# A change to a kernel

A Trainium2 kernel in raw Bass. Each change is traced through the code before it is run; then its result is given, and at the end why.

## The inputs

From the reference program:

~~~python
D_MODEL = 1024
BATCH = 1
SEQ = 256
DEPTH = 4
N_MIXERS = 3
ROPE_THETA = 500000.0
EPS = 1e-6
Q_BLOCK = 128
MASK_VALUE = -1e30
A_HEADS = 8
A_HEAD_DIM = D_MODEL // A_HEADS // 2
A_V_DIM = 2 * A_HEAD_DIM
A_ROT = A_HEAD_DIM // 4
B_HEADS = 16
B_Q_RANK = 384
B_KV_RANK = 256
B_NOPE = 64
B_ROPE = 32
B_V = 64
C_GROUPS = ((128, 1), (512, 4), (2048, 16))
C_HEADS = 16
C_HEAD_DIM = 64
C_ROT = C_HEAD_DIM // 4
C_BLOCK = 64
FFN_DIM = -(-8 * D_MODEL // (3 * 256)) * 256
N_A = (DEPTH + 2) // 3
N_B = (DEPTH + 1) // 3
N_C = DEPTH // 3
DEPTH_2 = 2
POOL_GROUPS = 4
POOL_GROUP_DIM = 64
POOL_WINDOWS = (2, 4, 8, 16)
D_POOL = POOL_GROUPS * POOL_GROUP_DIM
D_CONV = 256
CONV_WIDTH = 31
N_HEADS = 8
N_KV_HEADS = 2
HEAD_DIM = 64
D_ATTN = N_HEADS * HEAD_DIM
D_KV = N_KV_HEADS * HEAD_DIM
IDX_HEADS = 8
IDX_DIM = 64
TOPK_MAX = 256
ROPE_THETA_2 = 10000.0
N_BRANCH = 3
D_IN = sum(IN_SIZES)
D_FF = 2816
FFN_CONV_WIDTH = 3
LN_EPS = 1e-5
DEEPNORM_ALPHA = (2 * DEPTH_2) ** 0.25
def setup_inputs(seed=0):
    out = dict(first_inputs(seed))
    for name, value in second_inputs(seed + 1).items():
        if name != "x":
            out[name + "_2"] = value
    return out
def setup_inputs(seed=0):
    import zlib
    import numpy as np
    out = dict(_drawn_inputs(seed))
    spreads = {}
    factors = {'final_norm': 2.731,
     'a_subln': 2.762,
     'b_q_norm': 8.0,
     'b_kv_norm': 7.553,
     'b_in_2': 5.649,
     'conv_dw_b_2': 8.0,
     'conv_ln_g_2': 8.0,
     'conv_ln_b_2': 21.382,
     'ffn_dw_b_2': 6.285,
     'pool_scale_2': 4.004}
    for name, (base, spread) in spreads.items():
        noise = np.random.default_rng([zlib.crc32(name.encode()), seed]).standard_normal(out[name].shape)
        drawn = base * np.exp(spread * noise) if base else spread * noise
        out[name] = jnp.asarray(drawn.astype(out[name].dtype))
    for name, factor in factors.items():
        out[name] = (out[name] * factor).astype(out[name].dtype)
    return out
~~~

## The kernel

This version passes the check below. Parts that the changes do not touch are left out, as marked.

~~~python
import math
from contextlib import ExitStack
import numpy as np
import concourse.bass as bass
from concourse import mybir
F32 = mybir.dt.float32
F32R = mybir.dt.float32r
I32 = mybir.dt.int32
ALU = mybir.AluOpType
ACT = mybir.ActivationFunctionType
AX = mybir.AxisListType
P = 128
T = 256
NT = T // P
D = 1024
KT = D // P
FFN = 2816
# ... lines 18 to 24 left out
HD = 64
N_HEADS, N_KV, IDX_HEADS, TOPK = 8, 2, 8, 64
CONV_W, FCW = 31, 3
FF_2 = 2816
# ... lines 29 to 34 stand in the diff
           for kind, g in [("qk"[z], g) for g in range(C_GROUPS) for z in range(2)] + [("v", g) for g in range(C_GROUPS)]]
C_WO = 2 * len(C_UNITS)
# ... lines 37 to 48 left out
A_NORM_AT = {20: (0, 1), 25: (2,), 27: (3,)}
# ... lines 50 to 60 left out
M_UNITS = (["conv_a", "conv_g", "ki", "qi0", "qi1", "vw", "pool", "k", "q0", "q1"] + [("gate", g) for g in range(8)]
           + ["pool_out"] + [("gate", g) for g in range(8, 12)] + ["conv_out"])
M_TURNED = ("ki", "qi0", "qi1", "k", "q0", "q1")
M_ROT_AT = {6: 0, 8: 1, 10: 2, 16: 3, 18: 4, 20: 5}
M_IDX_AT = {11 + 2 * p: p for p in range(4)}
M_RESIDUAL = 3
# ... lines 67 to 74 stand in the diff
M_TURN_AT = {s + 2 + e: 2 * p + e for s, p in M_SCORES_AT.items() for e in range(2)}
M_VALUES_AT = {s + 4: p for s, p in M_SCORES_AT.items()}
SLOTS = 3
UNIT = 2048
# ... lines 79 to 84 left out
Z_POOL, Z_CONV, Z_Q, Z_K, Z_V, Z_QI, Z_KI, Z_WI, Z_GATE = 0, 256, 768, 1280, 1408, 1536, 2048, 2112, 2120
B_ROWS = ([(Z_POOL + P * i, P) for i in range(10)] + [(Z_K, HD), (Z_K + HD, HD)]
          + [(Z_QI + P * i, P) for i in range(4)] + [(Z_KI, HD)] + [(Z_GATE + P * i, P) for i in range(24)])
B_POOL, B_CONV, B_Q, B_K, B_QI, B_KI, B_GATE = 0, 2, 6, 10, 12, 16, 17
# ... lines 89 to 101 stand in the diff
        self.bank, self.free, self.done, self.step_done, self.step_free = bank, free, 0, 0, 0
class Unit:
    def __init__(self, index, loads, span=0, step_done=0):
        self.index, self.loads, self.slot = index, loads, index % SLOTS
        self.span, self.done, self.step_done = span, 0, step_done
    def at(self, i):
        u = Unit(self.index + i * self.span, self.loads)
        u.done = self.done + i * self.step_done
        return u
def build(nc, t, stages=99):
    with ExitStack() as ctx:
        def sb(name, shape, dt=F32, where=None):
            return (where or ctx).enter_context(nc.sbuf_tensor(name, shape, dt))
        def sem(name):
            return ctx.enter_context(nc.semaphore(name))
        raw = [sb(f"weights{s}", [P, UNIT]) for s in range(SLOTS)]
        w_hi = [sb(f"weights_hi{s}", [P, UNIT], F32R) for s in range(SLOTS)]
        w_lo = [sb(f"weights_lo{s}", [P, UNIT], F32R) for s in range(SLOTS)]
        xT = sb("xT", [P, KT, T])
        hT = sb("hT", [P, KT, T])
        lams = sb("lams", [P, 4])
        h_hi = sb("h_hi", [P, KT, T], F32R)
        h_lo = sb("h_lo", [P, KT, T], F32R)
        sq = sb("sq", [P, KT, T])
# ... lines 126 to 132 stand in the diff
        brow = sb("brow", [1, DEPTH_2, 136])
# ... lines 134 to 145 left out
        invf = sb("invf", [P, 1])
        wi = sb("wi", [P, 2, 8])
        m8 = sb("m8", [P, 8])
        idle = sb("idle", [P, 4])
        tiny = idle[:, 3:4]
        banks = [ctx.enter_context(nc.psum_tensor(f"bank{b}", [P, 512], F32)) for b in range(BANKS)]
        with ExitStack() as area:
            Q = sb("Q", [P, 6144], where=area)
            K = sb("K", [P, 6144], where=area)
            V = sb("V", [P, 6144], where=area)
# ... lines 156 to 193 left out
        rot = [rots[:, 2 * T * i:2 * T * (i + 1)] for i in range(2)]
        prow1 = hflat[:, 0:P]
# ... lines 196 to 231 left out
        tabd, inv_cnt = tab[:, 4:6, :], tab[:, 2:4, :]
# ... lines 233 to 242 stand in the diff
        rows_landed = sem("rows_landed")
        rows2_landed = sem("rows2_landed")
        consts_landed = sem("consts_landed")
# ... lines 246 to 258 left out
        squares_ready = sem("squares_ready")
        squares_added = sem("squares_added")
# ... lines 261 to 267 left out
        gains_landed = {"sq": sem("gains_landed_sq"), "Z": sem("gains_landed_z")}
# ... lines 269 to 337 left out
        def row_loads(part):
            out = []
            def add(at, src, c0=0, c1=P):
                n, done = src.shape[0], 0
                while done < n:
                    r = at + done
                    m = min(n - done, P - r % P)
                    dst = prow1 if r < P else prow2[:, r // P - 1, :]
                    if (r >= P) == part:
                        out.append((dst[r % P:r % P + m, c0:c1], src[done:done + m, :]))
                    done += m
            for name, rows in ROWS:
                a = t[name]
                if len(a.shape) == 1:
                    a = a.rearrange("(r n) -> r n", n=P)
                elif len(a.shape) == 2:
                    a = a.rearrange("l (r n) -> (l r) n", n=P)
                else:
                    a = a.rearrange("l c (r n) -> (l c r) n", n=P)
                add(ROW[name], a)
            for l in range(DEPTH_2):
                b, at = t["b_in_2"][l], ROW["b_in", l]
                for first, n, col in ((B_POOL, 10, Z_POOL), (B_QI, 4, Z_QI), (B_GATE, 24, Z_GATE)):
                    add(at + first, b[col:col + n * P].rearrange("(r n) -> r n", n=P))
                add(at + B_K, b[Z_K:Z_K + 2 * HD].rearrange("(r n) -> r n", n=P))
                for half in range(2):
                    k0 = Z_K + HD * (1 - half)
                    add(at + B_K + 1, b[k0:k0 + HD].rearrange("(r n) -> r n", n=HD), HD * half, HD * half + HD)
                    add(at + B_KI, b[Z_KI:Z_KI + HD].rearrange("(r n) -> r n", n=HD), HD * half, HD * half + HD)
            return out
        def rows_of(name, l):
            w = t[name] if l is None else t[name][l]
            return w.rearrange("(k p) n -> p k n", p=P)
        def view(width):
            return lambda slot: slot[:, 0:UNIT // width * width].rearrange("p (k n) -> p k n", n=width)
        def block_loads(name, l, n0, width=256, at=0, k=KT):
            w = rows_of(name, l)
            cols = slice(n0, n0 + width) if isinstance(n0, int) else bass.ds(n0, width)
# ... lines 376 to 382 left out
        def gate_loads(name, l, n0):
            w = rows_of(name, l)
            out = []
            for z in range(2):
                cols = slice(n0 + z * FFN, n0 + z * FFN + P) if isinstance(n0, int) else bass.ds(n0 + z * FFN, P)
# ... lines 388 to 394 left out
        units, items, total = [], {}, [0]
        @block.tensor
        def _(pe):
# ... lines 398 to 400 left out
            def count(s, n=1):
                tally[s.name] = tally.get(s.name, 0) + n
                return tally[s.name]
            def open_item(bank, released=True):
                if uses[bank]:
                    pe.wait_ge(bank_free[bank], uses[bank])
                uses[bank] += released
                return Item(bank, uses[bank])
            def close(ins, *what):
                n_done[0] += 1
                ins.then_inc(pe_done, 1)
                for w in what:
                    w.done = n_done[0]
            def next_unit(loads):
# ... lines 415 to 421 stand in the diff
                    u = Unit(total[0] + j, lambda r, j=j: loads(r, j), span=n, step_done=per)
# ... lines 423 to 425 left out
            def parts(u, width):
                return view(width)(w_hi[u.slot]), view(width)(w_lo[u.slot])
            def product(out, a, b, first, last):
                for n, (x, y) in enumerate(((a[0], b[0]), (a[0], b[1]), (a[1], b[0]))):
# ... lines 430 to 437 stand in the diff
                    for m, (o, c) in enumerate(zip(outs, cols)):
                        mm = product(o, [x[:, j, c:c + P] for x in w], s, j == 0 and m == 0, j == k - 1)
                return mm
            def halves(bank):
                return [banks[bank][:, 0:T], banks[bank][:, T:2 * T]]
# ... lines 443 to 448 left out
            def stats(bank, col, src, ts):
                for tt in range(NT):
                    for n, j in enumerate(ts):
                        mm = nc.tensor.matmul(banks[bank][:, col + tt:col + tt + 1], src[:, j, tt * P:(tt + 1) * P],
                                              ones[:, 0:1], start=(n == 0), stop=(n == len(ts) - 1))
                return mm
            def spread(bank, at, col, rs=rs):
                for tt in range(NT):
                    mm = nc.tensor.matmul(banks[bank][:, at + tt * P:at + (tt + 1) * P],
                                          rs[:, col + tt:col + tt + 1].to_broadcast([P, P]), ident[:],
                                          start=True, stop=True)
# ... lines 460 to 465 stand in the diff
                    x = open_item(j)
                    for kk in range(2):
                        for tt in range(NT):
                            mm = nc.tensor.transpose(banks[j][:, kk * T + tt * P:kk * T + (tt + 1) * P],
# ... lines 470 to 483 stand in the diff
                for j in range(0, ROW_TILES - 1, 4):
                    r = open_item(j // 4)
                    for jj in range(j, min(j + 4, ROW_TILES - 1)):
                        n = min(P, N_ROWS - (jj + 1) * P)
                        mm = nc.tensor.transpose(banks[r.bank][:, (jj - j) * P:(jj - j) * P + n], prow2[0:n, jj, :],
                                                 ident[0:n, 0:n])
                    close(mm, r)
# ... lines 491 to 507 stand in the diff
                    pe.wait_ge(rs_ready, count(rs_ready))
                    b = open_item(7)
                    close(spread(7, 0, 0), b)
                    items[norm[0]].append(b)
# ... lines 512 to 520 left out
            def residual_to_banks():
                for tt in range(NT):
                    for half in range(2):
                        x = open_item(2 * tt + half)
                        for kk in range(4):
                            nc.tensor.matmul(banks[x.bank][:, kk * P:(kk + 1) * P], xT[:, 4 * half + kk, tt * P:(tt + 1) * P],
# ... lines 527 to 535 stand in the diff
                out = None
                def step(u, n, first, last, at=None):
# ... lines 538 to 680 left out
            def attn_a(i):
# ... lines 682 to 716 left out
                def turn_back(pair):
                    pe.wait_ge(head_scaled, count(head_scaled))
                    if pair and A_OUT_BANK[pair - 1] == A_OUT_BANK[pair]:
                        pe.wait_ge(h_ready, gate + KT + pair)
# ... lines 721 to 725 left out
                def between(t):
# ... lines 727 to 734 left out
                    if t == A_WO:
                        pe.wait_ge(h_ready, gate + KT + 2)
                for n, (kind, pair) in enumerate(A_UNITS):
                    u = next_unit(block_loads("a_w_qkv", l, 1024 * "qkv".index(kind) + 256 * pair))
                    w = parts(u, 256)
# ... lines 740 to 746 stand in the diff
                        elif n:
                            mm = tiles([halves(x.bank)[half]], w, (half * P,), h)
# ... lines 749 to 762 left out
            def attn_b(i):
                gate = count(h_ready, KT) - KT
# ... lines 765 to 899 left out
            def attn_c(i):
# ... lines 901 to 903 left out
                S, TT, O = {}, {}, []
# ... lines 905 to 1000 left out
            def mix(l):
# ... lines 1002 to 1086 left out
                        TT[2 * p + e].used = n_done[0]
                def between(t):
# ... lines 1089 to 1095 stand in the diff
                    if t == M_POOLMIX:
                        pool_weights()
                    if t in M_CLN_AT:
                        conv_norm(M_CLN_AT[t])
# ... lines 1100 to 1171 left out
            for kind, arg in phases():
                if kind == "start":
# ... lines 1174 to 1182 stand in the diff
                    attn_b(arg)
                elif kind == "C":
                    attn_c(arg)
# ... lines 1186 to 1199 left out
        def _(sp):
            sp.dma_start(xrows, t["x"][0].rearrange("(t p) n -> p t n", p=P)).then_inc(x_landed, 16)
            def load(u, loads):
                for dst, src in loads:
                    sp.dma_start(dst(raw[u.slot]), src).then_inc(landed[u.slot], 16)
# ... lines 1205 to 1207 left out
            for l in range(DEPTH_2):
                head, body, tail = items[("ffn2", l), "up"]
                gains_at[head[0][0].index] = "Z", "ln1_g_2", "ln1_b_2", l
                gains_at[tail[0][0].index] = "sq", "ln2_g_2", "ln2_b_2", l
# ... lines 1212 to 1231 stand in the diff
                            sp.dma_start(final_gain, vector_row("final_norm", None)).then_inc(gains_landed[where], 16)
                        for z, name in enumerate((g, b)):
                            sp.dma_start(gains[where][:, z, :], vector_row(name, l)).then_inc(gains_landed[where], 16)
# ... lines 1235 to 1237 left out
                first, last = u.rounds
                with sp.Fori(first, last) as i:
                    for b in body:
                        sp.wait_ge(lo_ready, i * b.span + (b.index + 1 - SLOTS))
# ... lines 1242 to 1244 left out
            for q in range(2 * NT):
                tt, half = q // 2, slice(512 * (q % 2), 512 * (q % 2) + 512)
                sp.wait_ge(out_ready, q + 1)
                sp.dma_start(out[:, tt, half], x_t[:, tt, half]).then_inc(out_stored, 16)
            sp.wait_ge(out_stored, 16 * 2 * NT)
        @block.gpsimd
        def _(pool):
            gp = nc.gpsimd
            gp.memset(ones[:], 1.0).then_inc(ident_ready, 1)
            gp.memset(ident[:], 0.0).then_inc(ident_ready, 1)
# ... lines 1255 to 1260 left out
            def split_hidden():
                def step(j, at, n, i=None):
                    k = tiles_before + n + 1
                    pool.wait_ge(product_ready, k if i is None else i * 3 + k)
                    gp.tensor_copy(hid_hi[:, at], hT[:, j, :]).then_inc(hid_step, 1)
                    pool.wait_ge(hid_step, k if i is None else i * 3 + k)
                    gp.tensor_tensor(hid_lo[:, at], hT[:, j, :], hid_hi[:, at].bitcast(F32),
                                     ALU.subtract).then_inc(hidden_ready, 1)
# ... lines 1269 to 1274 left out
            def residual(l):
                pool.wait_ge(pe_done, items["ln1_g_2", "ln1_b_2", KT * l][3].done)
# ... lines 1277 to 1281 left out
            added = [0, 0, 0]
            def add_squares():
                pool.wait_ge(squares_ready, added[0])
                pool.wait_ge(h_ready, added[1])
                gp.tensor_tensor(sq[:, 0:4, :], sq[:, 0:4, :], sq[:, 4:8, :], ALU.add).then_inc(squares_added, 1)
                pool.wait_ge(squares_added, added[2] + 1)
                gp.tensor_tensor(sq[:, 0:2, :], sq[:, 0:2, :], sq[:, 2:4, :], ALU.add).then_inc(squares_added, 1)
                added[2] += 2
            for kind, arg in phases():
# ... lines 1291 to 1297 stand in the diff
                if kind == "B":
# ... lines 1299 to 1302 left out
                if kind == "second":
# ... lines 1304 to 1306 left out
                    for dst, src in row_loads(1):
                        pool.dma_start(dst, src).then_inc(rows2_landed, 16)
# ... lines 1309 to 1339 left out
        def _(act):
            tally = {}
            fn = nc.scalar.activation
            def count(s, n=1):
                tally[s.name] = tally.get(s.name, 0) + n
                return tally[s.name]
            def done(x, i=None):
                act.wait_ge(pe_done, x.done if i is None else i * x.step_done + x.done)
            def freed(x):
                act.wait_ge(bank_free[x.bank], x.free)
            def free(ins, x):
                ins.then_inc(bank_free[x.bank], 1)
# ... lines 1352 to 1370 stand in the diff
                            refill(u, i)
                elif loop:
                    for u in [u.at(i) for i in (1, 2) for u in loop]:
                        refill(u)
                for u in tail:
# ... lines 1376 to 1382 stand in the diff
                fn(tabd[:, 0, :], scr, ACT.Sin, scale=-1.0, bias=eps[:, 2:3]).then_inc(sines_ready, 1)
            def rms(source, at, ordered):
                freed(items["start"][1])
                for j, x in enumerate(source):
                    freed(x)
# ... lines 1388 to 1400 stand in the diff
            def whole_deviation(x, n, e, out):
# ... lines 1402 to 1408 left out
            norm = [None]
# ... lines 1410 to 1566 left out
            def attn_c(i):
                us, xs = items[i, "units"], items[i, "x"]
                S, TT, O = items[i, "S"], items[i, "T"], items[i, "O"]
# ... lines 1570 to 1587 left out
                for n in range(len(C_UNITS) + 4):
                    for half in range(2):
# ... lines 1590 to 1611 left out
                        if t_ in C_VALUES_AT and C_VALUES_AT[t_] % 2:
# ... lines 1613 to 1615 left out
                            nc.scalar.copy(out, pair_of(O[g]).rearrange("p m (c u) -> p m c u", c=4)).then_inc(hi_part, 1)
# ... lines 1617 to 1624 left out
            def ffn(tag, before):
                head, body, tail = items[tag, "up"]
                def step(j, n, u, x, i=None):
                    if i is not None or n:
                        refill(u, i)
                    act.wait_ge(bank_free[x.bank], x.free if i is None else i + x.free)
# ... lines 1631 to 1635 left out
                for j, (u, x) in enumerate(head):
                    step(j, j, u, x)
                with act.Fori(1, 7) as i:
                    for j, (u, x) in enumerate(body):
# ... lines 1640 to 1646 stand in the diff
                        done(x)
# ... lines 1648 to 1660 left out
                if not last:
                    for k in range(KT):
# ... lines 1663 to 1666 left out
                        nc.scalar.copy(h_hi[:, k, :], hT[:, k, :]).then_inc(hi_part, 1)
                if late:
                    refill(late.pop())
            def mix(l):
# ... lines 1671 to 1679 left out
                def evict(kind):
# ... lines 1681 to 1692 left out
                    elif kind in M_TURNED:
# ... lines 1694 to 1696 left out
                        offset(lambda m: pre[x.pre][:, m * T:(m + 1) * T], x, (B_KI, B_QI, B_QI + 2, B_K, B_Q, B_Q + 2)[k],
                               tiles=2 if k else 1, scale=-HD ** -0.5 if kind in ("q0", "q1") else 1.0)
# ... lines 1699 to 1761 left out
            def ffn2(tag, l, before):
                head, body, tail = items[tag, "up"]
                w, b = ROW["ffn_dw_w_2"] + l * FCW * 44 + 2 * 44, ROW["ffn_dw_b_2"] + l * 44
                def step(n, j, u, x, i=None):
# ... lines 1766 to 1768 left out
                    act.wait_ge(hidden_ready, k if i is None else i * 3 + k)
# ... lines 1770 to 1775 left out
                    act.wait_ge(bank_free[x.bank], x.free if i is None else i + x.free)
# ... lines 1777 to 1784 left out
                refills((tag, "down"), True)
            source = [items["start"][0]]
            n_ffn = 0
            for kind, arg in phases():
# ... lines 1789 to 1796 stand in the diff
                    norm[0] = arg
                elif kind in "ABC":
                    (attn_a if kind == "A" else attn_b if kind == "B" else attn_c)(arg)
                    source[0] = items[arg, "wo"]
# ... lines 1801 to 1812 left out
        def _(dve):
# ... lines 1814 to 1817 left out
            def count(s, n=1):
                tally[s.name] = tally.get(s.name, 0) + n
                return tally[s.name]
            def done(x, i=None):
                dve.wait_ge(pe_done, x.done if i is None else i * x.step_done + x.done)
            def freed(x, i=None):
                dve.wait_ge(bank_free[x.bank], x.free if i is None else i * x.step_free + x.free)
            def free(ins, x):
                ins.then_inc(bank_free[x.bank], 1)
# ... lines 1827 to 1830 left out
                    dve.wait_ge(dve_step, steps[0] - behind)
# ... lines 1832 to 1849 stand in the diff
                            refill(u, i)
                elif loop:
                    for u in [u.at(i) for i in (1, 2) for u in loop]:
                        refill(u)
                for u in tail:
                    refill(u)
            def start():
# ... lines 1857 to 1861 left out
                for a in (0, HD):
# ... lines 1863 to 1879 stand in the diff
                    ins = v_.tensor_tensor(lamp[:, 2 * n:2 * n + 2, :], lamv[:, 4 * n:4 * n + 2, :],
# ... lines 1881 to 1890 left out
                dve.wait_ge(consts_landed, 16 * 3)
# ... lines 1892 to 1894 left out
            def second():
                dve.wait_ge(consts_landed, 16 * 5)
                dve.wait_ge(pos_landed, 16)
                v_.tensor_copy(ang, pos_i).then_inc(area_free, 1)
                dve.wait_ge(area_free, 1)
                link(v_.tensor_scalar(ang, ang, invf[:, 0:1], None, ALU.mult))
                link(v_.tensor_scalar(turns, ang, 1.0 / (2 * math.pi), MAGIC, ALU.mult, ALU.add))
                link(v_.tensor_scalar(turns, turns, -MAGIC, None, ALU.add))
                for part in TWO_PI:
                    link(v_.scalar_tensor_tensor(ang, turns, -part, ang, ALU.mult, ALU.add))
                link(v_.tensor_scalar(red, ang, PI_IN, -PI_IN, ALU.min, ALU.max))
                v_.tensor_scalar(turns, red, -1.0, None, ALU.mult).then_inc(angles_ready, 1)
                dve.wait_ge(angles_ready, 1)
                v_.tensor_tensor(scr, turns, red, ALU.max).then_inc(angles_ready, 1)
# ... lines 1909 to 1930 left out
            def rms(tag, at, kind):
                ordered = by_class if kind == "C" else lambda x, natural: x
                for j in range(5):
                    if j < 4:
                        add_pair(j)
                    if j:
                        for k in (2 * j - 2, 2 * j - 1):
                            dve.wait_ge(hi_part, count(hi_part))
# ... lines 1939 to 1949 stand in the diff
                freed(items[norm[0]][0])
                v_.reciprocal(rs[:, 0:2], std[:, 0:2]).then_inc(rs_ready, 1)
            def spread_out(dst, table=None):
                b = items[norm[0]][1]
# ... lines 1954 to 2161 left out
            def attn_c(i):
                us, xs = items[i, "units"], items[i, "x"]
                S, TT, O = items[i, "S"], items[i, "T"], items[i, "O"]
# ... lines 2165 to 2181 left out
                for n in range(len(C_UNITS) + 4):
                    for half in range(2):
                        t_ = 2 * n + half
                        if half == 0 and n:
# ... lines 2186 to 2190 left out
                            for r in (0, 1, 2) if n == 3 else (n - 1,):
                                if n > 2 and r < len(C_UNITS) and C_UNITS[r][1] != "v":
                                    quad, kind, g = C_UNITS[r]
                                    dst = (qC if kind == "q" else kC)[:, quad % 2, g, :, :]
# ... lines 2195 to 2205 left out
                        if t_ in C_VALUES_AT and C_VALUES_AT[t_] % 2:
                            g = C_VALUES_AT[t_] // 2
                            dve.wait_ge(hi_part, count(hi_part))
                            hi, lo = (x[:, 2 * g:2 * g + 2, :].rearrange("p m (u c) -> p m c u", c=4) for x in (o_hi, o_lo))
                            src = banks[O[g].bank][:].rearrange("p (m c u) -> p m c u", m=2, c=4)
# ... lines 2211 to 2213 left out
            def ffn(tag, before):
                head, body, tail = items[tag, "up"]
                g0 = count(gate_ready, FT) - FT
                def step(j, n, u, x, i=None):
# ... lines 2218 to 2224 left out
                    dve.wait_ge(gate_ready, k if i is None else i * 3 + k)
                    k = before + n + 1
                    dve.wait_ge(hidden_ready, k if i is None else i * 3 + k)
# ... lines 2228 to 2231 left out
                for j, (u, x) in enumerate(head):
                    step(j, j, u, x)
                with dve.Fori(1, 7) as i:
                    for j, (u, x) in enumerate(body):
# ... lines 2236 to 2242 stand in the diff
                    dve.wait_ge(gains_landed["sq"], 48)
                else:
# ... lines 2245 to 2262 left out
                            v_.scalar_tensor_tensor(y_g[:, tt, c], x_t[:, tt, c], nmean[:, tt:tt + 1], gains["sq"][:, 0, c],
                                                    ALU.add, ALU.mult).then_inc(y_ready, 1)
# ... lines 2265 to 2271 left out
                            v_.scalar_tensor_tensor(x_t[:, tt, c], y_g[:, tt, c], rs[:, tt:tt + 1], gains["sq"][:, 1, c],
                                                    ALU.mult, ALU.add).then_inc(out_ready, 1)
# ... lines 2274 to 2442 left out
                        rotate(k, it[M_TURNED[k]], it["rot"][k], dsts[k], tabd[:, 0, :], tabd[:, 1, :], tiles=2 if k else 1)
# ... lines 2444 to 2497 left out
            def ffn2(tag, l, before):
                head, body, tail = items[tag, "up"]
# ... lines 2500 to 2503 left out
                def step(n, j, u, x, i=None):
# ... lines 2505 to 2515 left out
                    for m, tile in ((0, 0), (1, 22)):
                        o, b = pre[j][:, m * T:(m + 1) * T], banks[x.bank][:, m * T:(m + 1) * T]
                        at = chain0 + 2 * n + m + 1
                        dve.wait_ge(dve_step, at if i is None else i * 6 + at)
# ... lines 2520 to 2522 left out
                def make(j, n, i):
                    at = g0 + n + 1
                    dve.wait_ge(gate_ready, at if i is None else i * 3 + at)
                    at = before + n + 1
                    dve.wait_ge(hidden_ready, at if i is None else i * 3 + at)
# ... lines 2528 to 2538 left out
                source[:] = items[tag, "down"], ALPHA
            n_ffn = 0
            for kind, arg in phases():
                if kind == "start":
# ... lines 2543 to 2550 stand in the diff
                elif kind == "A":
                    attn_a(arg)
                elif kind == "B":
                    attn_b(arg)
# ... lines 2555 to 2574 left out
def constants():
    f = np.float32
    def rope(rot_dim):
        pos = np.arange(T, dtype=f)
        inv = (f(500000.0) ** (-np.arange(0, rot_dim, 2, dtype=f) / f(rot_dim))).astype(f)
        ang = (pos[:, None] * inv[None, :]).astype(f)
# ... lines 2581 to 2599 left out
    tab = np.stack([ca, sa, cb, sb_, ca[:, order], sa[:, order]], 1)
    rotm = np.stack([swap((0, 64), 8), swap((64,), 16), swap((0, 64), 32)], 1)
# ... lines 2602 to 2610 left out
    invf = f(10000.0) ** (-np.arange(32, dtype=f) / f(32))
    return {"c_tab": tab, "c_rotm": rotm, "c_cmask": cmask.reshape(P, NT * 4 * P), "c_inv_cnt": cnt,
            "c_invf": np.tile(invf.astype(f), 4)[:, None]}
# ... lines 2614 to 2632 left out
~~~

## The check

Each version is built for the chip and then run in the instruction-level simulator with its race detector on. The run must end, and the outputs must be finite and agree with the reference within bounds. A version can fail by a data race, a semaphore race, a deadlock, NaN or inf, wrong values, a read of memory that it has not written, or a refusal by the build. The simulator fills memory that was never written with NaN and refuses most reads of bytes that still belong to an earlier tile.

## Change 1, to the kernel above

~~~diff
--- before.py
+++ after.py
@@ -29,6 +29,9 @@
 POOL_WINDOWS = (2, 4, 8, 16)
 FILL, TAKEN, NEG = -3.0e38, float(np.float32(-3.3e38)), -1.0e30
 ROTATED_BEFORE_C = 16
+ADDED_BY_DVE = ((0, "attn_norm", 0), (1, "attn_norm", KT))
+ANGLES_IN = 2
+WARM = 8, 10
 SWAP_8 = [*range(8, 16), *range(8), *range(16, 32)]
 SWAP_16 = [*range(16, 32), *range(16)]
 C_UNITS = [(quad, kind, g) for quad in range(4)
@@ -67,8 +70,8 @@
 M_TAPS = {**{t: 5 for t in range(4, 11)}, **{t: 2 for t in range(11, 20)}, **{t: 3 for t in range(20, 23)}}
 M_POOLS, M_POOLMIX, M_POOLSPLIT = 15, 22, 23
 M_SEARCH = range(22, 31)
-M_CLN_AT = {24: 0, 26: 1, 28: 2, 30: 3}
-M_CLN_SPLIT = 32
+M_CLN_AT = {26: 0, 28: 1, 30: 2, 32: 3}
+M_CLN_SPLIT = 34
 M_SIGMOID_TO = 4
 M_SCORES_AT = {32: 0, 35: 1, 38: 2, 41: 3}
 M_SCALE_AT = {s + 1: p for s, p in M_SCORES_AT.items()}
@@ -89,13 +92,15 @@
 def row_starts():
     at, n = {}, 0
     for name, rows in ROWS:
+        if name == "ln_in_g_2":
+            first, n = n, P
         at[name] = n
         n += rows
     for l in range(DEPTH_2):
         at["b_in", l] = n
         n += len(B_ROWS)
-    return at, n
-ROW, N_ROWS = row_starts()
+    return at, first, n
+ROW, N_FIRST, N_ROWS = row_starts()
 ROW_TILES = -(-N_ROWS // P)
 class Item:
     def __init__(self, bank, free):
@@ -126,7 +131,7 @@
         pres = sb("pres", [P, 6 * T])
         rots = sb("rots", [P, 4 * T])
         tab = sb("tab", [P, 6, T])
-        rotm = sb("rotm", [P, 3, P])
+        rotm = sb("rotm", [P, P])
         ident = sb("ident", [P, P])
         ones = sb("ones", [P, P])
         pcol = sb("pcol", [P, ROW_TILES * P])
@@ -233,10 +238,13 @@
         relu = [hflat[:, 0:512], hflat[:, 512:1024]]
         expoMT = [Z[:, 0:512], Z[:, 512:1024]]
         pos_i = tab[:, 4, :].bitcast(I32)
-        ang, turns, scr, red = (K[:, 1024 + T * i:1024 + T * (i + 1)] for i in range(4))
+        ang, turns, scr, red = (V[:, 4096 + T * i:4096 + T * (i + 1)] for i in range(4))
         pe_done = sem("pe_done")
         bank_free = [sem(f"bank_free{b}") for b in range(BANKS)]
         landed = [sem(f"weights_landed{s}") for s in range(SLOTS)]
+        half_landed = sem("half_landed")
+        half_hi = sem("half_hi")
+        half_lo = sem("half_lo")
         hi_ready = sem("hi_ready")
         lo_ready = sem("lo_ready")
         x_landed = sem("x_landed")
@@ -415,7 +423,10 @@
                 u = Unit(total[0], loads)
                 total[0] += 1
                 units.append(u)
-                pe.wait_ge(lo_ready, u.index + 1)
+                if u.index:
+                    pe.wait_ge(lo_ready, u.index + 1)
+                else:
+                    pe.wait_ge(half_lo, 1)
                 return u
             def loop_units(loads, n, rounds, per):
                 for j in range(n):
@@ -430,8 +441,10 @@
                     mm = nc.tensor.matmul(out, x, y, start=(first and n == 0), stop=(last and n == 2),
                                           skip_group_check=True)
                 return mm
-            def tiles(outs, w, cols, src, k=KT, gate=None):
+            def tiles(outs, w, cols, src, k=KT, gate=None, halved=False):
                 for j in range(k):
+                    if halved and j == k // 2:
+                        pe.wait_ge(lo_ready, 1)
                     if gate is not None:
                         pe.wait_ge(h_ready, gate + j + 1)
                     s = [x[:, j, :] for x in src]
@@ -460,6 +473,14 @@
                 return mm
             def start():
                 pe.wait_ge(ident_ready, 3)
+                x = open_item(7)
+                for n in range(WARM[0]):
+                    mm = nc.tensor.matmul(banks[7][:, 0:P], ident[:], ones[:], start=True, stop=True)
+                close(mm, x)
+                items["warm"] = [x]
+                pe.wait_ge(rows_landed, 16 * len(row_loads(0)))
+                r = open_item(4)
+                close(nc.tensor.transpose(banks[4][:, 0:N_FIRST], prow1[0:N_FIRST, :], ident[0:N_FIRST, 0:N_FIRST]), r)
                 pe.wait_ge(x_landed, 16)
                 xs = []
                 for j in range(4):
@@ -470,14 +491,16 @@
                                                      xrows[:, tt, (2 * j + kk) * P:(2 * j + kk + 1) * P], ident[:])
                     close(mm, x)
                     xs.append(x)
-                pe.wait_ge(rows_landed, 16 * len(row_loads(0)))
-                r = open_item(4)
-                close(nc.tensor.transpose(banks[4][:, 0:P], prow1, ident[:]), r)
                 items["start"] = xs, r
                 for b in (5, 6):
                     x = open_item(b)
                     close(nc.tensor.matmul(banks[b][:, 0:P], ident[:], ident[:], start=True, stop=True), x)
                     items["idle", b] = x
+                x = open_item(7)
+                for n in range(WARM[1]):
+                    mm = nc.tensor.matmul(banks[7][:, 0:P], ident[:], ones[:], start=True, stop=True)
+                close(mm, x)
+                items["warm"].append(x)
             def rows2():
                 pe.wait_ge(rows2_landed, 16 * len(row_loads(1)))
                 out = []
@@ -491,17 +514,11 @@
                     out.append(r)
                 items["rows2"] = out
             norm = [None]
-            items["summed"] = []
             def norm_sums():
                 if norm[0]:
-                    if norm[0] in items["summed"]:
-                        pe.wait_ge(squares_added, count(squares_added, 2))
-                        tiles_left = range(2)
-                    else:
-                        pe.wait_ge(squares_ready, count(squares_ready, 4))
-                        tiles_left = range(KT)
+                    pe.wait_ge(squares_added, count(squares_added, 2))
                     s = open_item(7)
-                    close(stats(7, 0, sq, tiles_left), s)
+                    close(stats(7, 0, sq, range(2)), s)
                     items[norm[0]] = [s]
             def norm_spread():
                 if norm[0]:
@@ -527,9 +544,9 @@
                                              ident[:], start=(kk == 0), stop=False, skip_group_check=True)
                         token_items.append(x)
             token_items = []
-            def rotation(r, x, m, n=2 * T, lo=0, hi=P, i=None):
+            def rotation(r, x, n=2 * T, lo=0, hi=P, i=None):
                 pe.wait_ge(bank_free[x.bank], x.free if i is None else i * x.step_free + x.free)
-                close(nc.tensor.matmul(banks[r.bank][lo:hi, 0:n], rotm[lo:hi, m, lo:hi],
+                close(nc.tensor.matmul(banks[r.bank][lo:hi, 0:n], rotm[lo:hi, lo:hi],
                                        pre[x.pre][lo:hi, 0:n], start=True, stop=True), r)
             def deep(name, l, n_units, src, tag, bank0, ready, looped=False, between=None):
                 head, loop, tail = [], [], []
@@ -740,7 +757,7 @@
                     x = open_item(n % 2)
                     x.pre = n % 3
                     if n == 0:
-                        close(tiles(halves(x.bank), w, (0, P), h, gate=gate), x, u)
+                        close(tiles(halves(x.bank), w, (0, P), h, gate=gate, halved=i == 0), x, u)
                     for half in range(2):
                         if kind == "v":
                             mm = token_major(halves(x.bank)[half], w, slice(0, 256), half)
@@ -1089,7 +1106,7 @@
                     if t in M_ROT_AT:
                         k = M_ROT_AT[t]
                         r = open_item(2 + k % 2)
-                        rotation(r, it[M_TURNED[k]], 2, n=2 * T if k else T)
+                        rotation(r, it[M_TURNED[k]], n=2 * T if k else T)
                         rr.append(r)
                     if t in M_IDX_AT:
                         index_scores(M_IDX_AT[t])
@@ -1174,9 +1191,7 @@
                     start()
                 elif kind == "rms":
                     norm[0] = arg
-                    if arg[1] == "ffn_norm" or arg[0] % 3 != 1 and arg[0]:
-                        items["summed"].append(arg)
-                        count(squares_ready, 4)
+                    count(squares_ready, 4)
                 elif kind == "A":
                     attn_a(arg)
                 elif kind == "B":
@@ -1212,20 +1227,23 @@
             n = 0
             while n < len(units):
                 u = units[n]
-                if n == 1:
-                    sp.wait_ge(rows_landed, 16 * len(row_loads(0)))
-                    for dst, name in ((tab, "c_tab"), (rotm, "c_rotm"), (invf, "c_invf")):
-                        sp.dma_start(dst[:], t[name]).then_inc(consts_landed, 16)
+                if n == SLOTS:
+                    for dst, src in ((tab, t["c_tab"]), (rotm, t["c_rotm"][:, 2, :]), (invf, t["c_invf"])):
+                        sp.dma_start(dst[:], src).then_inc(consts_landed, 16)
                     for v, name in enumerate(("a_lambda_q1", "a_lambda_k1", "a_lambda_q2", "a_lambda_k2")):
                         for l in range(2):
                             sp.dma_start(lamv[:, 2 * v + l, :], t[name][l:l + 1, :].to_broadcast([P, HD])).then_inc(lam_landed, 16)
-                if n == 2:
                     for (a, b, col) in ((0, P, Z_V), (P, P + 8, Z_WI)):
                         sp.dma_start(brow[0:1, :, a:b], t["b_in_2"][:, col:col + b - a].unsqueeze(0)).then_inc(consts_landed, 16)
                 if not u.span:
                     if u.index >= SLOTS:
                         sp.wait_ge(lo_ready, u.index + 1 - SLOTS)
-                    load(u, u.loads)
+                    if u.index:
+                        load(u, u.loads)
+                    else:
+                        w = rows_of("a_w_qkv", 0)
+                        for a, b, landing in ((0, 4, half_landed), (4, 6, landed[0]), (6, 8, landed[0])):
+                            sp.dma_start(view(256)(raw[0])[:, a:b, :], w[:, a:b, 0:256]).then_inc(landing, 16)
                     if u.index in gains_at:
                         where, g, b, l = gains_at[u.index]
                         if l is None:
@@ -1291,7 +1309,9 @@
                 if kind == "rms":
                     added[0] += 4
                     added[1] += KT
-                    if arg in items["summed"]:
+                    if arg in ADDED_BY_DVE:
+                        added[2] += 2
+                    else:
                         add_squares()
                 if kind == "A":
                     added[1] += 4
@@ -1352,19 +1372,29 @@
             def round_unit(slot, nth, i=None, step=0):
                 act.wait_ge(landed[slot], 32 * nth if i is None else i * (32 * step) + 32 * nth)
                 nc.scalar.copy(w_hi[slot][:], raw[slot][:]).then_inc(hi_ready, 1)
+            def round_first(half):
+                at = slice(half * UNIT // 2, (half + 1) * UNIT // 2)
+                if half == 0:
+                    act.wait_ge(half_landed, 16)
+                    nc.scalar.copy(w_hi[0][:, at], raw[0][:, at]).then_inc(half_hi, 1)
+                else:
+                    act.wait_ge(landed[0], 32)
+                    nc.scalar.copy(w_hi[0][:, at], raw[0][:, at]).then_inc(hi_ready, 1)
             def refill(u, i=None):
                 if i is None and u.index + SLOTS >= total[0]:
                     return
                 done(u, i)
                 round_unit(u.slot, u.index // SLOTS + 2, i, u.span // SLOTS)
             late = []
-            def refills(tag, hold=False):
+            def refills(tag, hold=False, behind_first=None):
                 head, loop, tail = items[tag, "units"]
                 if hold:
                     late.append((tail or head)[-1])
                     head, tail = (head, tail[:-1]) if tail else (head[:-1], tail)
                 for u in head:
                     refill(u)
+                    if behind_first and u is head[0]:
+                        behind_first()
                 if loop and loop[-1].at(2).index + SLOTS < total[0]:
                     with act.Fori(1, 3) as i:
                         for u in loop:
@@ -1376,7 +1406,10 @@
                     refill(u)
             for dst, src in row_loads(0):
                 act.dma_start(dst, src).then_inc(rows_landed, 16)
-            round_unit(0, 1)
+            x = items["start"][0][1]
+            done(x)
+            free(nc.scalar.copy(xT[:, 2:4, :], banks[x.bank][:].rearrange("p (m n) -> p m n", m=2)), x)
+            round_first(0)
             def second():
                 act.wait_ge(angles_ready, 2)
                 fn(tabd[:, 1, :], red, ACT.Sin)
@@ -1388,13 +1421,16 @@
                     for k in (2 * j, 2 * j + 1):
                         fn(ordered(h_hi[:, k, :], False), ordered(xT[:, k, :], True), ACT.Identity,
                            scale=pcol[:, at + k:at + k + 1], bias=eps[:, 3:4]).then_inc(hi_part, 1)
+                    if j == 1 and not late:
+                        round_first(1)
+                if not late:
+                    round_unit(1, 1)
                 for j in range(4):
                     s = slice(2 * j, 2 * j + 2)
                     fn(ordered(sq[:, s, :], False), ordered(xT[:, s, :], True), ACT.Square).then_inc(squares_ready, 1)
                 if late:
                     refill(late.pop())
                 else:
-                    round_unit(1, 1)
                     round_unit(2, 1)
             def norm_deviation():
                 deviation(items[norm[0]][0], ((0, 2, D),))
@@ -1640,7 +1676,7 @@
                         step(j, j, u, x, i)
                 for u, x in tail:
                     step(0, FT - 1, u, x)
-                refills((tag, "down"), True)
+                refills((tag, "down"), True, second if tag[1] == ANGLES_IN else None)
             def ln(tag, source, last):
                 if tag[0] == "ln_in_g_2":
                     for q, x in enumerate(source):
@@ -1789,8 +1825,6 @@
                 if kind == "lambda":
                     act.wait_ge(lam_sums, 1)
                     fn(lame[:], lams[:], ACT.Exp).then_inc(lam_exps, 1)
-                elif kind == "second":
-                    second()
                 elif kind == "rms":
                     c = arg[1] == "attn_norm" and arg[0] % 3 == 2
                     rms(source[0], ROW[arg[1]] + arg[2], by_class if c else lambda x, natural: x)
@@ -1832,18 +1866,34 @@
             def rest(slot, nth, i=None, step=0):
                 dve.wait_ge(hi_ready, nth if i is None else i * step + nth)
                 v_.tensor_tensor(w_lo[slot][:], raw[slot][:], w_hi[slot][:].bitcast(F32), ALU.subtract).then_inc(lo_ready, 1)
+            def rest_first(half):
+                at = slice(half * UNIT // 2, (half + 1) * UNIT // 2)
+                if half == 0:
+                    dve.wait_ge(half_hi, 1)
+                    v_.tensor_tensor(w_lo[0][:, at], raw[0][:, at], w_hi[0][:, at].bitcast(F32), ALU.subtract).then_inc(half_lo, 1)
+                else:
+                    dve.wait_ge(hi_ready, 1)
+                    v_.tensor_tensor(w_lo[0][:, at], raw[0][:, at], w_hi[0][:, at].bitcast(F32), ALU.subtract).then_inc(lo_ready, 1)
+            def add_squares():
+                n = count(squares_added, 2) - 1
+                dve.wait_ge(squares_ready, count(squares_ready, 4))
+                v_.tensor_tensor(sq[:, 0:4, :], sq[:, 0:4, :], sq[:, 4:8, :], ALU.add).then_inc(squares_added, 1)
+                dve.wait_ge(squares_added, n)
+                v_.tensor_tensor(sq[:, 0:2, :], sq[:, 0:2, :], sq[:, 2:4, :], ALU.add).then_inc(squares_added, 1)
             def refill(u, i=None):
                 if i is None and u.index + SLOTS >= total[0]:
                     return
                 rest(u.slot, u.index + SLOTS + 1, i, u.span)
             late = []
-            def refills(tag, hold=False):
+            def refills(tag, hold=False, behind_first=None):
                 head, loop, tail = items[tag, "units"]
                 if hold:
                     late.append((tail or head)[-1])
                     head, tail = (head, tail[:-1]) if tail else (head[:-1], tail)
                 for u in head:
                     refill(u)
+                    if behind_first and u is head[0]:
+                        behind_first()
                 if loop and loop[-1].at(2).index + SLOTS < total[0]:
                     with dve.Fori(1, 3) as i:
                         for u in loop:
@@ -1863,17 +1913,22 @@
                     v_.memset(sign[a:a + 8, 0:1], -1.0)
                 link(v_.memset(sign[HD:HD + 16, 1:2], -1.0))
                 xs, r = items["start"]
+                done(r)
+                free(v_.tensor_copy(pcol[:, 0:N_FIRST], banks[r.bank][:, 0:N_FIRST]), r)
+                freed(r)
                 for j, x in enumerate(xs):
-                    done(x)
-                    free(v_.tensor_copy(xT[:, 2 * j:2 * j + 2, :], banks[x.bank][:].rearrange("p (m n) -> p m n", m=2)), x)
-                done(r)
-                free(v_.tensor_copy(pcol[:, 0:P], banks[r.bank][:, 0:P]), r)
-                freed(r)
+                    if j != 1:
+                        done(x)
+                        free(v_.tensor_copy(xT[:, 2 * j:2 * j + 2, :], banks[x.bank][:].rearrange("p (m n) -> p m n", m=2)), x)
+                    freed(x)
+                rest_first(0)
                 for b in (5, 6):
                     x = items["idle", b]
                     done(x)
                     free(v_.tensor_copy(rot[b - 5][:, 0:P], banks[b][:, 0:P]), x)
-                rest(0, 1)
+                for x in items["warm"]:
+                    done(x)
+                    free(v_.tensor_copy(rot[0][:, 0:P], banks[x.bank][:, 0:P]), x)
             def lambdas():
                 dve.wait_ge(lam_landed, 16 * 8)
                 for n in range(2):
@@ -1939,11 +1994,20 @@
                             v_.scalar_tensor_tensor(ordered(h_lo[:, k, :], False), ordered(xT[:, k, :], True),
                                                     pcol[:, at + k:at + k + 1], ordered(h_hi[:, k, :].bitcast(F32), False),
                                                     ALU.mult, ALU.subtract).then_inc(h_ready, 1)
-                if late:
+                    if j == 2 and not late:
+                        rest_first(1)
+                first = not late
+                if first:
+                    rest(1, 2)
+                if tag in ADDED_BY_DVE:
+                    add_squares()
+                else:
+                    count(squares_added, 2)
+                    count(squares_ready, 4)
+                if first:
+                    rest(2, 3)
+                else:
                     refill(late.pop())
-                else:
-                    rest(1, 2)
-                    rest(2, 3)
                 norm[0] = tag
             norm = [None]
             def deviations():
@@ -2236,7 +2300,7 @@
                         step(j, j, u, x, i)
                 for u, x in tail:
                     step(0, FT - 1, u, x)
-                refills((tag, "down"), True)
+                refills((tag, "down"), True, second if tag[1] == ANGLES_IN else None)
                 source[:] = items[tag, "down"], None
             def ln(tag, last):
                 if tag[0] == "ln_in_g_2":
@@ -2543,8 +2607,6 @@
                     start()
                 elif kind == "lambda":
                     lambdas()
-                elif kind == "second":
-                    second()
                 elif kind == "rms":
                     c = "ABC"[arg[0] % 3] if arg[1] == "attn_norm" else None
                     rms(arg, ROW[arg[1]] + arg[2], c)
~~~

### Trace

1. Hunks in order.
- Constants: `ADDED_BY_DVE`, `ANGLES_IN`, `WARM`; `M_CLN_AT` moves to 26..32, `M_CLN_SPLIT` to 34.
- `row_starts`: a gap up to row 128 before `ln_in_g_2`; `N_FIRST` is new.
- `rotm` becomes `[P, P]`; `ang, turns, scr, red` move from K to `V[:, 4096:5120]`; three semaphores are added.
- PE: unit 0 waits `half_lo`; `tiles` gets `halved`; `start` gets warm matmuls in bank 7 and an earlier row transpose; `norm_sums` always uses `squares_added`.
- SP: constants move to `n == SLOTS`; unit 0 loads as three DMAs.
- Pool: skips the two tags that DVE adds.
- ACT and DVE: halves of unit 0, ACT copies `xs[1]`, DVE `add_squares`, and `second` runs inside `refills`.

2. Unit 0 on SP and ACT. Parts (0,4), (4,6), (6,8) go to `half_landed`, `landed[0]`, `landed[0]`, so the values are 16 and 32. `view(256)` gives 8 blocks, so k 0..3 are columns 0:1024, which is `round_first(0)`'s slice. The next refill of slot 0 has index//SLOTS+2 = 2 and waits for 64, reached after two more DMAs. The totals agree with the old 32 per unit.

3. Unit 0 on DVE and PE. `half_hi`=1 lets `rest_first(0)` write w_lo columns 0:1024, giving `half_lo`=1. `rest_first(1)` waits `hi_ready` 1 and makes `lo_ready` 1. PE runs j=0..3 after `half_lo`, and at j=4 meets `pe.wait_ge(lo_ready, 1)`. The j loop is outer, so no product touches the second half sooner. Unit 3 overwrites raw[0] after `lo_ready` 1; the first half's reader is an earlier DVE instruction, DVE is strict FIFO, and ACT's read lies behind `half_hi`. `rest(1, 2)` and `rest(2, 3)` wait for `hi_ready` 2 and 3, produced in ACT's order `round_first(1)`, `round_unit(1,1)`, `round_unit(2,1)`. The numbering is intact.

4. Can the first rms lock? ACT does j=0 and j=1 (`hi_part` 4), then `round_first(1)`, which needs only a DMA. DVE at j=2 has consumed `hi_part` 4, then waits `hi_ready` 1. PE at j=4 needs `lo_ready` 1 and `h_ready` 5; DVE gives both without needing PE. No cycle is present.

5. `start` on PE. Bank 7 opens with uses 0, so there is no wait; eight matmuls read `ident` and `ones` after `ident_ready` 3. The row transpose into bank 4 and banks 0..3, 5, 6 follow. The second `open_item(7)` waits `bank_free[7]` 1. DVE reaches that copy after r, xs 0, 2, 3, ACT's release of bank 1, `half_hi`, and banks 5 and 6. All PE work for those precedes the blocked wait. ACT's `done(x)` on xs[1] likewise has its producer earlier on PE. The later bank 7 opener waits for 2, which both warm copies supply.

6. Does `rot[0][:, 0:P]` race? Bank 5's copy and two warm copies write it on DVE. The second warm copy follows the first through bank 7's release and PE. The first warm copy follows bank 5's copy, with bank 6's between, by the engine alone. The Trainium skill says VectorE's queue is strict FIFO and that an instruction drains before the next starts, warning only that a read after write needs a semaphore. Nothing printed reads the dummy before rotation overwrites it. This write after write stays in order.

7. xT and pcol. ACT writes tiles 2..3 and increments `bank_free[1]`; DVE's loop does `freed(x)` for all four, and ACT's rms does `freed(x)` as well as `freed(items["start"][1])`. Every reader has a wait, including same-engine reads.

8. Rows. PE transposes `prow1[0:N_FIRST, :]` to `banks[4][:, 0:N_FIRST]` with a matching ident corner, and DVE copies only those columns. Columns N_FIRST..127 belong to no name in `ROW`, so no lookup lands there. `row_loads(1)` starts at r = 128, and the last transpose size uses the new `N_ROWS`. The ROWS list and `prow2`'s place are left out. `rotm` shrinks by 1024 bytes per partition; one more row tile in `pcol` would add 512.

9. `rotm`. Only index 2 is used at the one changed call; the new tensor loads `t["c_rotm"][:, 2, :]`, a [P, P] view. The shapes match `rotm[lo:hi, lo:hi]`.

10. Squares. Old "summed" excluded only (0, attn_norm) and (1, attn_norm), exactly `ADDED_BY_DVE`. Layer 0 attn: DVE n = 2-1 = 1; after its first add it waits for 1, then gives 2. Layer 0 ffn: Pool has `added[2]`=2, waits 3 between adds, ends at 4. Layer 1 attn: DVE counts to 6, waits 5. PE waits 2, 4, 6. Could two engines' increments mix? Pool's next adds need the next rms's squares, which follow PE's use of the previous sum. The in-place reads of sq have the wait between them.

11. SP constants. The `rows_landed` wait goes; it guarded none of tab, rotm, invf. The `n == SLOTS` block stands before unit 3's `lo_ready` wait, so `lambdas` cannot starve. `consts_landed` still totals 80. The 48 wait shares its semaphore with the two brow DMAs. Formerly, too, no wait stood between the constants at n=1 and brow at n=2, so the in-flight set is not new. This remains a small doubt, not caused by the move.

12. `second` inside ffn of layer 2. tabd is `tab[:, 4:6]`, the C-order tables, last needed by attn_c in layer 2, so overwriting after it is sound. DVE calls it behind the first head refill; ACT at the same place waits `angles_ready` 2. DVE's `second` waits only consts, pos and its own increments, so ACT's later refills do not block it. Is pos issued before this point? The pos DMA, `phases` and other users of `area_free` are left out. The area at `V[:, 4096:5120]` has its ffn-time users left out as well.

13. Conv norm shift. The last step at 32 precedes `M_CLN_SPLIT` 34, and `conv_out` is unit 23, near t = 46, so the split precedes its use. At 32 and 34 the steps meet scores and a turn; the bodies are left out.

14. Weighing. No printed line gives a certain failure. The riskiest new access is PE's read of unit 0's second half, closed by `pe.wait_ge(lo_ready, 1)`. The residual risk is the moved `second` and the shifted conv norm, in unseen code; the forecast is a pass.

Verdict before the run: it passes the check (chance of passing: 71 in 100).

### Result

The version failed with a data race.

~~~text
RaceCondition: Single-core race (core 0)
WRITE(rots) without proper synchronization with prior op WRITE(rots) which is DVE instruction #14, but this WRITE is only synchronized with DVE instructions through #12.
Prior Instruction I-17662 : DVE TensorCopy wait:S[pe_done]>=7 out=[dt.float32@rots_set:[[1024, 128], [1, 128]]] in=[dt.float32@bank5_set:[[512, 128], [1, 128]]]  update:S[bank_free5]++1
Current Instruction I-17666 : DVE TensorCopy wait:S[pe_done]>=1 out=[dt.float32@rots_set:[[1024, 128], [1, 128]]] in=[dt.float32@bank7_set:[[512, 128], [1, 128]]]  update:S[bank_free7]++1
~~~

## Trying a fix

The message pairs two DVE writes of `rots`. PE closes the first warm group as 1, the row transpose as 2, four x tiles as 3 to 6 and bank 5 as 7. So the prior write, with `pe_done` >= 7, is bank 5's copy into `rot[0][:, 0:P]`; the current one, with `pe_done` >= 1 and bank 7, is the first warm copy into those same bytes. A count of 1 precedes bank 5's copy and orders nothing after DVE #14; known completion stops at #12. Step 6 relied on engine order for this write after write. The added `for x in items["warm"]:` loop set it off. A repair needs bank 5's copy complete first: its `bank_free` count supplies that without claiming other `rots` columns. `freed(x)` in the warm loop settles each warm write too.

~~~diff
--- before.py
+++ after.py
@@ -1927,7 +1927,9 @@
                     done(x)
                     free(v_.tensor_copy(rot[b - 5][:, 0:P], banks[b][:, 0:P]), x)
+                freed(items["idle", 5])
                 for x in items["warm"]:
                     done(x)
                     free(v_.tensor_copy(rot[0][:, 0:P], banks[x.bank][:, 0:P]), x)
+                    freed(x)
             def lambdas():
                 dve.wait_ge(lam_landed, 16 * 8)
~~~

Bank 5's copy raises `bank_free[5]` to 1 before the new wait, and the warm copies raise `bank_free[7]` to 1 and 2 before theirs, so no wait needs later work. Later increments of either semaphore follow PE's reopening wait, hence the counted increments. No count or space changes. The greater risk is a second fault hidden so far: the moved `second`, its area in V, or the shifted conv norm, whose surroundings are left out. A pass is more likely than not. Chance of passing: 69 in 100.

The patched version passed the check.

The pass confirms that the `bank_free[5]` wait closes the reported pair, and the feared second fault did not show; the patched version was not run on a chip. It cures the race. The `freed(x)` in the warm loop adds order beyond that: the second warm copy was already behind the first through PE, and after the last wait no further write stands in `start()`. No run tested either line alone.

## Why change 1 failed

The race detector's message supplies the rule for DVE: two overlapping writes of that engine need a wait or an explicit drain between them, the wait directly or through another engine. Before the change the two dummy copies in `start()` went to `rot[0]` and `rot[1]`, disjoint halves of `rots`, each written once in this block, so no wait was needed.

On a chip likely only the checker objects: the Trainium skill calls VectorE strict FIFO with a drain after each operation, and its measured stale cases are reads after writes. The values are dummies that no printed line reads.

The trace in hindsight. Step 6 stood at the exact pair and closed it wrongly: "The first warm copy follows bank 5's copy, with bank 6's between, by the engine alone." It took strict FIFO and the drain as completed order, although the check includes a race detector. Its "warning only" also left out that the VectorE page calls the drain a start-to-start gap and says that a next operation which is not held starts earlier.

The printed code does not rely on DVE order alone either: `start()` gains `freed(x)` behind DVE's own copies, and `add_squares` waits on `squares_added` between two DVE adds. Those waits also serve reads after writes, but the two adds both write `sq[:, 0:2, :]` as well. Asking which semaphore covers bank 5's copy would have shown that `done(x)` for the first warm item waits only for `pe_done` 1. The patched version answers that question with `freed(items["idle", 5])`.

Step 6 is right that the second warm copy is ordered after the first, through bank 7's release and PE. Step 14's "No printed line gives a certain failure" falls with step 6's sentence on the first warm copy.

To carry over. When a change adds a write over bytes that an earlier instruction of the same engine writes, PE's matmuls aside, name the semaphore waits or the explicit drain that put it after that write, directly or through another engine, even if the data is dead. Queue order alone did not satisfy this race detector.
